# Splitting the low halves of the last sample's value pages between GpSimd and VectorE

A Trainium2 kernel in raw Bass, reviewed for correctness before it was run.

## The reference

~~~python
import math
import jax, jax.numpy as jnp
from jax import lax
import numpy as np
D_MODEL = 1024
BATCH = 1
SEQ = 256
DEPTH = 2
DEC_BATCH = 8
DEC_SEQ = 8
PAST_LEN = 2048
PAGE_SIZE = 128
HEAD_DIM = 128
DN_HEADS = 4
MOBA_HEADS = 4
DN_WIDTH = DN_HEADS * HEAD_DIM
MOBA_WIDTH = MOBA_HEADS * HEAD_DIM
MIX_WIDTH = DN_WIDTH + MOBA_WIDTH
DN_CONV = 4
DN_CHUNK = 64
MOBA_BLOCK = 256
MOBA_TOPK = 3
MOBA_QCHUNK = 32
SC_CONV = 3
FFN_CONV = 3
D_FF = 2816
N_ATT_LAYERS = (DEPTH + 1) // 2
N_CONV_LAYERS = DEPTH // 2
OFF_DN_QKV = 0
OFF_DN_Z = 3 * DN_WIDTH
OFF_DN_BETA = OFF_DN_Z + DN_WIDTH
OFF_DN_A = OFF_DN_BETA + DN_HEADS
OFF_MB_QKV = OFF_DN_A + DN_HEADS
IN_MIX_WIDTH = OFF_MB_QKV + 3 * MOBA_WIDTH
DEEPNORM_ALPHA = (2.0 * DEPTH) ** 0.25
DEEPNORM_BETA = (8.0 * DEPTH) ** -0.25
LN_EPS = 1e-5
NORM_EPS = 1e-6
NEG_INF = -1e30
kernel_name = "hybrid_gdn_moba_shortconv_step"
def layer_norm(x, g, b):
    xf = x.astype(jnp.float32)
    mu = jnp.mean(xf, -1, keepdims=True)
    var = jnp.mean(jnp.square(xf - mu), -1, keepdims=True)
    return ((xf - mu) * lax.rsqrt(var + LN_EPS) * g.astype(jnp.float32) + b.astype(jnp.float32)).astype(x.dtype)
def rms_norm(x):
    xf = x.astype(jnp.float32)
    return xf * lax.rsqrt(jnp.mean(jnp.square(xf), -1, keepdims=True) + NORM_EPS)
def l2_norm(x):
    xf = x.astype(jnp.float32)
    return xf * lax.rsqrt(jnp.sum(jnp.square(xf), -1, keepdims=True) + NORM_EPS)
def causal_dwconv(x, w, buf):
    width = w.shape[0]
    t = x.shape[1]
    xp = jnp.concatenate([buf.astype(x.dtype), x], axis=1)
    y = xp[:, 0:t] * w[0]
    for i in range(1, width):
        y = y + xp[:, i:i + t] * w[i]
    return y, xp[:, t:]
def gated_delta_rule(q, k, v, g, beta, s0):
    bsz, t, h, _ = q.shape
    c = min(DN_CHUNK, t)
    n = -(-t // c)
    pad = n * c - t
    def chunks(a):
        a = jnp.pad(a, ((0, 0), (0, pad)) + ((0, 0),) * (a.ndim - 2))
        a = a.reshape((bsz, n, c) + a.shape[2:])
        return jnp.moveaxis(a, (1, 3), (0, 2))
    qc, kc, vc, gc, bc = (chunks(a) for a in (q, k, v, g, beta))
    incl = jnp.tril(jnp.ones((c, c), bool))
    strict = jnp.tril(jnp.ones((c, c), bool), -1)
    eye = jnp.eye(c, dtype=jnp.float32)
    def step(s, inp):
        qi, ki, vi, gi, bi = inp
        gcum = jnp.cumsum(gi, -1)
        diff = gcum[..., :, None] - gcum[..., None, :]
        decay = jnp.where(incl, jnp.exp(jnp.where(incl, diff, 0.0)), 0.0)
        kb = ki * bi[..., None]
        lower = jnp.where(strict, jnp.einsum('bhid,bhjd->bhij', kb, ki) * decay, 0.0)
        tmat = lax.linalg.triangular_solve(eye + lower, jnp.broadcast_to(eye, lower.shape),
                                           left_side=True, lower=True, unit_diagonal=True)
        u = tmat @ (vi * bi[..., None])
        w = tmat @ (kb * jnp.exp(gcum)[..., None])
        v_new = u - w @ s
        intra = jnp.einsum('bhid,bhjd->bhij', qi, ki) * decay
        out = (qi * jnp.exp(gcum)[..., None]) @ s + intra @ v_new
        g_last = gcum[..., -1:]
        s = s * jnp.exp(g_last)[..., None] + jnp.einsum('bhcd,bhce->bhde', ki * jnp.exp(g_last - gcum)[..., None], v_new)
        return s, out
    s, out = lax.scan(step, s0, (qc, kc, vc, gc, bc))
    out = jnp.moveaxis(out, (0, 2), (1, 3)).reshape(bsz, n * c, h, -1)[:, :t]
    return out, s
def moba_attend(q, k_all, v_all, pos0):
    bsz, t, h, dh = q.shape
    length = k_all.shape[1]
    nb = -(-length // MOBA_BLOCK)
    pad = nb * MOBA_BLOCK - length
    kp = jnp.pad(k_all, ((0, 0), (0, pad), (0, 0), (0, 0)))
    vp = jnp.pad(v_all, ((0, 0), (0, pad), (0, 0), (0, 0)))
    kb = jnp.moveaxis(kp.reshape(bsz, nb, MOBA_BLOCK, h, dh), 3, 1)
    vb = jnp.moveaxis(vp.reshape(bsz, nb, MOBA_BLOCK, h, dh), 3, 1)
    k_mean = jnp.mean(kb.astype(jnp.float32), axis=3)
    qh = jnp.moveaxis(q, 2, 1)
    q_pos = pos0 + jnp.arange(t)
    own = q_pos // MOBA_BLOCK
    gate = jnp.einsum('bhtd,bhnd->bhtn', qh.astype(jnp.float32), k_mean)
    gate = jnp.where(jnp.arange(nb)[None, :] < own[:, None], gate, NEG_INF)
    n_sel = min(MOBA_TOPK, nb)
    _, sel = lax.top_k(gate, n_sel)
    sel_ok = jnp.arange(n_sel)[None, :] < own[:, None]
    blocks = jnp.concatenate([sel.astype(jnp.int32),
                              jnp.broadcast_to(own.astype(jnp.int32)[None, None, :, None], (bsz, h, t, 1))], -1)
    ok = jnp.concatenate([sel_ok, jnp.ones((t, 1), bool)], -1)
    r = n_sel + 1
    qc = math.gcd(t, MOBA_QCHUNK)
    nq = t // qc
    qs = jnp.moveaxis(qh.reshape(bsz, h, nq, qc, dh), 2, 0)
    bs = jnp.moveaxis(blocks.reshape(bsz, h, nq, qc, r), 2, 0)
    ps = q_pos.reshape(nq, qc)
    oks = ok.reshape(nq, qc, r)
    kflat = kb.reshape(bsz, h, nb, MOBA_BLOCK * dh)
    vflat = vb.reshape(bsz, h, nb, MOBA_BLOCK * dh)
    slopes = jnp.asarray(2.0 ** (-8.0 * np.arange(1, h + 1) / h), jnp.float32)
    scale = dh ** -0.5
    def attend(args):
        qi, bi, pi, oki = args
        idx = bi.reshape(bsz, h, qc * r, 1)
        kg = jnp.take_along_axis(kflat, idx, axis=2).reshape(bsz, h, qc, r, MOBA_BLOCK, dh)
        vg = jnp.take_along_axis(vflat, idx, axis=2).reshape(bsz, h, qc, r, MOBA_BLOCK, dh)
        s_pos = bi[..., None] * MOBA_BLOCK + jnp.arange(MOBA_BLOCK)
        dist = pi[:, None, None] - s_pos
        allowed = oki[:, :, None] & (dist >= 0)
        logits = (jnp.einsum('bhqd,bhqrsd->bhqrs', qi.astype(jnp.float32), kg.astype(jnp.float32)) * scale
                  - slopes[:, None, None, None] * dist.astype(jnp.float32))
        logits = jnp.where(allowed, logits, NEG_INF)
        p = jax.nn.softmax(logits.reshape(bsz, h, qc, r * MOBA_BLOCK), axis=-1).reshape(logits.shape)
        return jnp.einsum('bhqrs,bhqrsd->bhqd', p, vg.astype(jnp.float32)).astype(q.dtype)
    out = lax.map(attend, (qs, bs, ps, oks))
    out = jnp.moveaxis(out, 0, 2).reshape(bsz, h, t, dh)
    return jnp.moveaxis(out, 1, 2).reshape(bsz, t, h * dh)
def mix_even(x, pos0, past_kv, s0, conv0, w_in, conv_w, a_log, dt_bias, norm_w, w_out):
    bsz, t, _ = x.shape
    hcat = x @ w_in
    dn_qkv = hcat[..., OFF_DN_QKV:OFF_DN_Z]
    dn_z = hcat[..., OFF_DN_Z:OFF_DN_BETA]
    dn_b = hcat[..., OFF_DN_BETA:OFF_DN_A]
    dn_a = hcat[..., OFF_DN_A:OFF_MB_QKV]
    mb_qkv = hcat[..., OFF_MB_QKV:].reshape(bsz, t, 3, MOBA_HEADS, HEAD_DIM)
    qkv, conv_new = causal_dwconv(dn_qkv, conv_w, conv0)
    qkv = jax.nn.silu(qkv).reshape(bsz, t, 3, DN_HEADS, HEAD_DIM)
    q = l2_norm(qkv[:, :, 0]) * HEAD_DIM ** -0.5
    k = l2_norm(qkv[:, :, 1])
    v = qkv[:, :, 2].astype(jnp.float32)
    beta = jax.nn.sigmoid(dn_b.astype(jnp.float32))
    g = -jnp.exp(a_log.astype(jnp.float32)) * jax.nn.softplus(dn_a.astype(jnp.float32) + dt_bias.astype(jnp.float32))
    o_dn, s = gated_delta_rule(q, k, v, g, beta, s0.astype(jnp.float32))
    o_dn = rms_norm(o_dn) * norm_w.astype(jnp.float32) * jax.nn.silu(dn_z.reshape(bsz, t, DN_HEADS, HEAD_DIM).astype(jnp.float32))
    o_dn = o_dn.reshape(bsz, t, DN_WIDTH).astype(x.dtype)
    mq, mk, mv = mb_qkv[:, :, 0], mb_qkv[:, :, 1], mb_qkv[:, :, 2]
    if past_kv is None:
        k_all, v_all = mk, mv
    else:
        k_all = jnp.concatenate([past_kv[0].astype(mk.dtype), mk], axis=1)
        v_all = jnp.concatenate([past_kv[1].astype(mv.dtype), mv], axis=1)
    o_mb = moba_attend(mq, k_all, v_all, pos0)
    y = jnp.concatenate([o_dn, o_mb], axis=-1) @ w_out
    return y, s.astype(x.dtype), conv_new, mk, mv
def shortconv_mix(x, w_in, conv_w, buf, w_out):
    gate_b, gate_c, xh = jnp.split(x @ w_in, 3, axis=-1)
    u, buf_new = causal_dwconv(gate_c * xh, conv_w, buf)
    return (gate_b * u) @ w_out, buf_new
def conv_ffn(x, w_up, conv_w, buf, w_down):
    u, gt = jnp.split(x @ w_up, 2, axis=-1)
    uc, buf_new = causal_dwconv(u, conv_w, buf)
    return (jax.nn.gelu(uc, approximate=False) * gt) @ w_down, buf_new
def trunk(x, pos0, past_kv, dn_s0, dn_c0, sc_c0, ffn_c0, w_in_mix, dn_conv_w, dn_a_log, dn_dt_bias, dn_norm_w,
          w_out_mix, w_in_sc, sc_conv_w, w_out_sc, ln_mix_g, ln_mix_b, w_up, ffn_conv_w, w_down, ln_ffn_g, ln_ffn_b):
    ks, vs, dns, dncs, sccs, ffcs = [], [], [], [], [], []
    for layer in range(DEPTH):
        i = layer // 2
        if layer % 2 == 0:
            y, s, dnc, k_new, v_new = mix_even(x, pos0, past_kv(i), dn_s0[i], dn_c0[i], w_in_mix[i], dn_conv_w[i],
                                               dn_a_log[i], dn_dt_bias[i], dn_norm_w[i], w_out_mix[i])
            ks.append(k_new)
            vs.append(v_new)
            dns.append(s)
            dncs.append(dnc)
        else:
            y, scc = shortconv_mix(x, w_in_sc[i], sc_conv_w[i], sc_c0[i], w_out_sc[i])
            sccs.append(scc)
        x = layer_norm(DEEPNORM_ALPHA * x + y, ln_mix_g[layer], ln_mix_b[layer])
        y, ffc = conv_ffn(x, w_up[layer], ffn_conv_w[layer], ffn_c0[layer], w_down[layer])
        ffcs.append(ffc)
        x = layer_norm(DEEPNORM_ALPHA * x + y, ln_ffn_g[layer], ln_ffn_b[layer])
    return x, jnp.stack(ks), jnp.stack(vs), jnp.stack(dns), jnp.stack(dncs), jnp.stack(sccs), jnp.stack(ffcs)
def setup_inputs(seed: int = 0) -> dict:
    key = jax.random.key(seed)
    keys = iter(jax.random.split(key, 32))
    def nrm(shape, scale=1.0):
        return jax.random.normal(next(keys), shape, jnp.float32) * scale
    n_pages = PAST_LEN // PAGE_SIZE
    n_used = DEC_BATCH * n_pages
    n_pool = n_used + max(1, n_used // 4)
    kv_shape = (N_ATT_LAYERS, n_pool, PAGE_SIZE, MOBA_HEADS, HEAD_DIM)
    page_table = jax.random.permutation(next(keys), n_pool)[:n_used].reshape(DEC_BATCH, n_pages).astype(jnp.int32)
    dt = jnp.exp(jax.random.uniform(next(keys), (N_ATT_LAYERS, DN_HEADS), jnp.float32, math.log(1e-3), math.log(1e-1)))
    return {
        "x_prompt": nrm((BATCH, SEQ, D_MODEL)),
        "x_sample": nrm((DEC_BATCH, DEC_SEQ, D_MODEL)),
        "cache_k": nrm(kv_shape),
        "cache_v": nrm(kv_shape),
        "state_dn": nrm((N_ATT_LAYERS, DEC_BATCH, DN_HEADS, HEAD_DIM, HEAD_DIM), 0.1),
        "state_dn_conv": nrm((N_ATT_LAYERS, DEC_BATCH, DN_CONV - 1, 3 * DN_WIDTH)),
        "state_sc_conv": nrm((N_CONV_LAYERS, DEC_BATCH, SC_CONV - 1, D_MODEL)),
        "state_ffn_conv": nrm((DEPTH, DEC_BATCH, FFN_CONV - 1, D_FF)),
        "page_table": page_table,
        "w_in_mix": nrm((N_ATT_LAYERS, D_MODEL, IN_MIX_WIDTH), D_MODEL ** -0.5),
        "dn_conv_w": nrm((N_ATT_LAYERS, DN_CONV, 3 * DN_WIDTH), DN_CONV ** -0.5),
        "dn_a_log": jnp.log(jax.random.uniform(next(keys), (N_ATT_LAYERS, DN_HEADS), jnp.float32, 1.0, 16.0)),
        "dn_dt_bias": dt + jnp.log(-jnp.expm1(-dt)),
        "dn_norm_w": 1.0 + nrm((N_ATT_LAYERS, HEAD_DIM), 0.02),
        "w_out_mix": nrm((N_ATT_LAYERS, MIX_WIDTH, D_MODEL), DEEPNORM_BETA * MIX_WIDTH ** -0.5),
        "w_in_sc": nrm((N_CONV_LAYERS, D_MODEL, 3 * D_MODEL), D_MODEL ** -0.5),
        "sc_conv_w": nrm((N_CONV_LAYERS, SC_CONV, D_MODEL), SC_CONV ** -0.5),
        "w_out_sc": nrm((N_CONV_LAYERS, D_MODEL, D_MODEL), DEEPNORM_BETA * D_MODEL ** -0.5),
        "ln_mix_g": 1.0 + nrm((DEPTH, D_MODEL), 0.02),
        "ln_mix_b": nrm((DEPTH, D_MODEL), 0.02),
        "w_up": nrm((DEPTH, D_MODEL, 2 * D_FF), D_MODEL ** -0.5),
        "ffn_conv_w": nrm((DEPTH, FFN_CONV, D_FF), FFN_CONV ** -0.5),
        "w_down": nrm((DEPTH, D_FF, D_MODEL), DEEPNORM_BETA * D_FF ** -0.5),
        "ln_ffn_g": 1.0 + nrm((DEPTH, D_MODEL), 0.02),
        "ln_ffn_b": nrm((DEPTH, D_MODEL), 0.02),
    }
def reference(x_prompt, x_sample, cache_k, cache_v, state_dn, state_dn_conv, state_sc_conv, state_ffn_conv, page_table,
              w_in_mix, dn_conv_w, dn_a_log, dn_dt_bias, dn_norm_w, w_out_mix, w_in_sc, sc_conv_w, w_out_sc,
              ln_mix_g, ln_mix_b, w_up, ffn_conv_w, w_down, ln_ffn_g, ln_ffn_b):
    bp = x_prompt.shape[0]
    dt = x_prompt.dtype
    dn0 = jnp.zeros((N_ATT_LAYERS, bp, DN_HEADS, HEAD_DIM, HEAD_DIM), dt)
    dnc0 = jnp.zeros((N_ATT_LAYERS, bp, DN_CONV - 1, 3 * DN_WIDTH), dt)
    scc0 = jnp.zeros((N_CONV_LAYERS, bp, SC_CONV - 1, D_MODEL), dt)
    ffc0 = jnp.zeros((DEPTH, bp, FFN_CONV - 1, D_FF), dt)
    y_prompt, k_p, v_p, dn_p, dnc_p, scc_p, ffc_p = trunk(
        x_prompt, 0, lambda i: None, dn0, dnc0, scc0, ffc0, w_in_mix, dn_conv_w, dn_a_log, dn_dt_bias, dn_norm_w,
        w_out_mix, w_in_sc, sc_conv_w, w_out_sc, ln_mix_g, ln_mix_b, w_up, ffn_conv_w, w_down, ln_ffn_g, ln_ffn_b)
    db, n_pages = page_table.shape
    past_len = n_pages * PAGE_SIZE
    def past_kv(i):
        kp = cache_k[i, page_table].reshape(db, past_len, MOBA_HEADS, HEAD_DIM)
        vp = cache_v[i, page_table].reshape(db, past_len, MOBA_HEADS, HEAD_DIM)
        return kp, vp
    y_sample, k_s, v_s, dn_s, dnc_s, scc_s, ffc_s = trunk(
        x_sample, past_len, past_kv, state_dn, state_dn_conv, state_sc_conv, state_ffn_conv, w_in_mix, dn_conv_w,
        dn_a_log, dn_dt_bias, dn_norm_w, w_out_mix, w_in_sc, sc_conv_w, w_out_sc, ln_mix_g, ln_mix_b, w_up,
        ffn_conv_w, w_down, ln_ffn_g, ln_ffn_b)
    return (y_prompt, y_sample, k_p, v_p, k_s, v_s, dn_p, dn_s, dnc_p, dnc_s, scc_p, scc_s, ffc_p, ffc_s)
_drawn_inputs = setup_inputs
def setup_inputs(seed=0):
    import zlib
    import numpy as np
    out = dict(_drawn_inputs(seed))
    spreads = {}
    factors = {'dn_norm_w': 8.0, 'cache_v': 2.867}
    for name, (base, spread) in spreads.items():
        noise = np.random.default_rng([zlib.crc32(name.encode()), seed]).standard_normal(out[name].shape)
        drawn = base * np.exp(spread * noise) if base else spread * noise
        out[name] = __import__('jax').numpy.asarray(drawn.astype(out[name].dtype))
    for name, factor in factors.items():
        out[name] = (out[name] * factor).astype(out[name].dtype)
    return out
~~~

## The kernel before

This version passed the check below.

Parts that the change does not touch are left out, as marked.

~~~python
from contextlib import ExitStack
import concourse.bass as bass
from concourse import mybir
F32 = mybir.dt.float32
F32R = mybir.dt.float32r
I32 = mybir.dt.int32
ALU = mybir.AluOpType
ACT = mybir.ActivationFunctionType
AX = mybir.AxisListType
P = 128
D = 1024
KD = D // P
SEQ, NB, NT = 256, 8, 8
SMP = NB * NT
TOK = SEQ + SMP
H, HD = 4, 128
PAST, PAGE, POOL = 2048, 128, 160
NPG = PAST // PAGE
BLK = 256
NBLK = PAST // BLK
TOPK = 3
DFF = 2816
KF = DFF // P
DNW = 3 * H * HD
ALPHA = 4.0 ** 0.25
SCALE = HD ** -0.5
LN_EPS, NORM_EPS = 1e-5, 1e-6
NEG = -1e30
SLOPES = [2.0 ** (-8.0 * (h + 1) / H) for h in range(H)]
TILES = [(0, 128), (128, 128), (256, 64)]
WD = 356
WF = 348
LD, LF = 344, 336
SLOT_MIX, SLOT_OUT, SLOT_FFN, SLOT_DOWN, SLOT_SC = 7, 2, KF // 2, 6, 6
S_MIX = 0
S_OUT = S_MIX + SLOT_MIX
S_UP = [S_OUT + SLOT_OUT]
S_DOWN = [S_UP[0] + SLOT_FFN]
S_SC = S_DOWN[0] + SLOT_DOWN
S_SCO = S_SC + SLOT_SC
S_UP.append(S_SCO + SLOT_OUT)
S_DOWN.append(S_UP[1] + SLOT_FFN)
S_END = S_DOWN[1] + SLOT_DOWN
CREDIT = 4
PA_DN, PA_SC, PA_LMG, PA_LMB, PA_NW, PA_N = 0, 48, 72, 88, 104, 105
PB_F, PB_LFG, PB_LFB, PB_N = 0, 66, 82, 98
PC_N = 66
SEMS = """
params_in xtok_in hist_in wba_in pt_in raw_in k_in0 k_in1 v_in0 v_in1 s0_in0 stores
hi_done lo_done chunk_done rel_act conv_step
kT_mm kT_hi kT_lo q_fp q_hi q_lo s_mm biased summed own_mm own_biased row shifted p_exp pT_mm pT_hi pT_lo recip
v_hi v_lo v_mm o_row o_mm o_hi o_lo
gelu_done h_done hh_done hid_ready sc_prod
pe_step act_step dve_step pool_step
""".split()
class Steps:
    def __init__(self, sem, names):
        self.sem, self.names, self.made = sem, names, []
        self.value = {n: i + 1 for i, n in enumerate(names)}
    def up(self, ins, name):
        self.made.append(name)
        assert self.names[len(self.made) - 1] == name, (name, len(self.made))
        ins.then_inc(self.sem, 1)
    def wait(self, eng, name):
        eng.wait_ge(self.sem, self.value[name])
STEPS = {
    "pe": """
xT0 xT1 xT2 xT3 xT4 xT5 xT6 xT7 parT histT ba dntail0 dntail1 dntail2 ss0 ss1 ss2 ss3 ss4 ss5 ss6 ss7 cum0 kk0 tok0
cum1 kk1 cum2 tok1 kk2 tok2 invw0 invw1 invw2 ksT invw3 invw4 invw5 ks2 invu3 invu4 invu5 invw6 invw7 invw8 invu6
invu7 invu8 invw9 invw10 invu9 invu10 invw11 invw12 invu11 invu12 invw13 invw14 invu13 invu14 invw15 invw16 invu15
invu16 vn0 vn2 o0 st0 o2 ks1 stS0 vn1 stS1 o1 st1 stS2 stS3 oss0 oss1 oss2 oss3 kvT0 kvT1 kvT2 ps0 ps1 kvT3 kvT4 kvT5
pT0 pT1 pT2 po0 po1 f0_hist mean0 stat0 f0_tail0 f0_tail1 f0_tail2 f0_tail3 f0_tail4 f0_tail5 mean1 stat1
sc_hist sc_tail0 sc_tail1 f1_hist mean2 stat2 f1_tail0 f1_tail1 f1_tail2 f1_tail3 f1_tail4 f1_tail5 mean3 stat3 yT0
# ... lines 74 to 115 left out
def trunk_program(nc, a, o):
    ctx = ExitStack()
    with ctx:
        def sb(name, shape, dt=F32, stack=ctx):
            return stack.enter_context(nc.sbuf_tensor(name, shape, dt))
        s = {n: ctx.enter_context(nc.semaphore(n)) for n in SEMS}
        bank = [ctx.enter_context(nc.psum_tensor(f"bank{i}", [P, 512], F32)) for i in range(8)]
# ... lines 123 to 184 left out
        s3 = ExitStack()
        vring = sb("vring", [P, 2, 4, 512], stack=s3)
        sbias = sb("sbias", [P, 2, 576], stack=s3)
        keyb = sb("keyb", [P, 512], stack=s3)
# ... lines 189 to 223 left out
        PE, AC, DV, PO = step["pe"], step["act"], step["dve"], step["pool"]
        spares = [0, 0, 0]
        def spare(e):
            spares[e] += 1
            return scrap[:, e, spares[e] - 1:spares[e]]
        def t4(x, n=P):
            return x.rearrange("p (h c) -> p h c", h=H)
        def tri(t):
            return (upper[:], lower[:]) if t < 2 else (upper8[:], lower8[:])
        def mid(x, n):
            return x.rearrange("p (a c) -> p a c", a=1).to_broadcast([x.shape[0], n, x.shape[1]])
        def last(x, n):
            return x.rearrange("p (c a) -> p c a", a=1).to_broadcast([x.shape[0], x.shape[1], n])
        def gate(i, t, n=P):
            return gates[0:n, i, 4 * t:4 * t + 4]
        B_, X_, NX, L1, EB, BETA, G_, GC, EGC, NBE, KD_, GL, EGL = range(13)
        T_ = [tP[:, 0, :], tP[:, 1, :], tS[:]]
        TT = [ttP[:, 0, :], ttP[:, 1, :], ttS[:]]
        L_ = [lP[:, 0, :], lP[:, 1, :], lS[:]]
        IN = [inP[:, 0, :], inP[:, 1, :], inS[:]]
# ... lines 244 to 254 left out
        INV = [(l, t) for l in range(7) for t in range(3) if t < 2 or l < 3]
        smp = sc0[:, 3328:4096].rearrange("p (c w) -> p c w", w=SMP)
        def head(c, t):
            return qk3[:, c, 128 * t:128 * t + 128] if t < 2 else smp[:, c, :]
        def weight(i):
            return raw[:, bass.ds(i % 2 * (KD * 512), KD * 512)].rearrange("p (k c) -> p k c", c=512)
        def vec(pack, row):
            return par[:, pack, row:row + 1]
        par2 = par[:, :, :].rearrange("p a c -> p (a c)")
        l2n = sc0[:, 0:8 * LD].rearrange("p (c w) -> p c w", w=LD)
        vr = vring[:, :, :, :].rearrange("p a j c -> p (a j c)")
        pl0 = vr[:, 0:512].rearrange("p (h c) -> p h c", h=H)
        pl1 = vr[:, 512:1536].rearrange("p (h c) -> p h c", h=H)
        pT = vr[:, 1536:3072]
        PROMPT = {1: "kv0", 3: "scores", 5: "kv1", 10: "turn", 13: "values"}
        vh = hi[:, 1].rearrange("p k c -> p (k c)").rearrange("p (w j c) -> p w j c", w=2, c=512)
        vl = lo[:, 1].rearrange("p k c -> p (k c)").rearrange("p (w j c) -> p w j c", w=2, c=512)
        UNITS, VUNITS = 16, 8
        ALL, VALL = NB * UNITS, NB * VUNITS
        VALUES = {8: (1, 0), 10: (1, 1), 12: (1, 2), 14: (1, 3), 0: (2, 4), 2: (2, 5), 4: (2, 6), 5: (2, 7)}
        ROUND_V = {5: (1, 0), 7: (1, 1), 9: (1, 2), 11: (1, 3), 13: (1, 4), 15: (1, 5), 1: (2, 6), 3: (2, 7)}
        def place(page):
            return page % 4 * 4 + page // 4
        def after(eng, sem, value):
            if not isinstance(value, int) or value > 0:
                eng.wait_ge(s[sem], value)
        last2 = acc[:, :]
        mbh = mb[:, :].rearrange("p (c w) -> p c w", w=TOK)
        CONV = [48, 48 + 3 * KF + 3 * KD]
        REL = [32, 32 + KF + KD]
        TAIL_BANK = (4, 7, 6)
        REL_SC, CONV_SC = 32 + KF, 48 + 3 * KF
        def hraw_y(t):
            return cb[0:TILES[t][1], D * t:D * t + D]
        block = ctx.enter_context(nc.Block())
        @block.sync
        def _(sp_):
            w_mix = a["w_in_mix"][0].rearrange("(k p) c -> p k c", p=P)
            w_out = a["w_out_mix"][0].rearrange("(k p) c -> p k c", p=P)
            w_sc = a["w_in_sc"][0].rearrange("(k p) c -> p k c", p=P)
            w_so = a["w_out_sc"][0].rearrange("(k p) c -> p k c", p=P)
            def slot_free(n):
                sp_.wait_ge(s["lo_done"], 2 * (n - 1))
                sp_.wait_ge(s["raw_in"], 32 * n)
            def load_whole(n, src, nk=KD):
                sp_.dma_start(weight(n)[:, 0:nk, :], src).then_inc(s["raw_in"], 32)
            sp_.dma_start(ptab[:, :], a["page_table"].rearrange("(a b) n -> a (b n)", a=1)).then_inc(s["pt_in"], 16)
            sp_.dma_start(xtok[:, 0:2, :], a["x_prompt"][0].rearrange("(t p) d -> p t d", p=P)).then_inc(s["xtok_in"], 16)
            sp_.dma_start(xtok[0:SMP, 2, :], a["x_sample"].rearrange("b t d -> (b t) d")).then_inc(s["xtok_in"], 16)
            for n in range(SLOT_MIX):
                if n == 1:
                    sp_.wait_ge(s["raw_in"], 32)
                if n > 1:
                    slot_free(n)
                c0 = 512 * n if n < 4 else 2056 + 512 * (n - 4)
                load_whole(n, w_mix[:, :, c0:c0 + 512])
            slot_free(S_OUT)
            load_whole(S_OUT, w_out[:, :, 0:512])
            DV.wait(sp_, "stS3")
            AC.wait(sp_, "oT1")
            DV.wait(sp_, "pages")
            def load_pages(ring, cache, landed, n):
                words = [sp_.value_load(pair[0:1, 2 * n + j:2 * n + j + 1], min_val=0, max_val=POOL * POOL - 1)
                         for j in range(2)]
                for j, w in enumerate(words):
                    for u, x in enumerate((w % POOL, w // POOL)):
                        sp_.dma_start(ring[:, n % 2, 2 * j + u, :], cache[bass.ds(x, 1)].rearrange("o p h d -> (o p) (h d)"))\
                           .then_inc(s[f"{landed}{n % 2}"], 16)
            for n in range(4 * NB + 5):
                if n < 4 * NB:
                    after(sp_, "kT_mm", 4 * n - 4)
                    load_pages(kring, a["cache_k"][0], "k_in", n)
                if n == 5:
                    PE.wait(sp_, "po1")
                if n >= 5:
                    after(sp_, "v_lo", 2 * (n - 5) - 2)
                    load_pages(vring, a["cache_v"][0], "v_in", n - 5)
            sp_.wait_ge(s["stores"], 16 * 11)
            slot_free(S_OUT + 1)
            load_whole(S_OUT + 1, w_out[:, :, 512:1024])
            def feed_forward(layer):
                w_up = a["w_up"][layer].rearrange("(k p) c -> p k c", p=P)
                w_dn = a["w_down"][layer].rearrange("(k p) c -> p k c", p=P)
                with sp_.Fori(0, SLOT_FFN) as i:
                    slot_free(i + S_UP[layer])
                    w = weight(i + S_UP[layer])
                    sp_.dma_start(w[:, :, 0:256], w_up[:, :, bass.ds(i * 256, 256)]).then_inc(s["raw_in"], 16)
                    sp_.dma_start(w[:, :, 256:512], w_up[:, :, bass.ds(i * 256 + DFF, 256)]).then_inc(s["raw_in"], 16)
                with sp_.Fori(0, 2) as i:
                    for k in range(3):
                        n = 3 * i + (S_DOWN[layer] + k)
                        nk = min(KD, KF - KD * k)
                        slot_free(n)
                        load_whole(n, w_dn[:, KD * k:KD * k + nk, bass.ds(i * 512, 512)], nk)
            feed_forward(0)
            with sp_.Fori(0, 4) as i:
                slot_free(i + S_SC)
                w = weight(i + S_SC)
                sp_.dma_start(w[:, :, 0:256], w_sc[:, :, bass.ds(i * 256 + D, 256)]).then_inc(s["raw_in"], 16)
                sp_.dma_start(w[:, :, 256:512], w_sc[:, :, bass.ds(i * 256 + 2 * D, 256)]).then_inc(s["raw_in"], 16)
            with sp_.Fori(0, 2) as i:
                slot_free(i + (S_SC + 4))
                load_whole(i + (S_SC + 4), w_sc[:, :, bass.ds(i * 512, 512)])
            with sp_.Fori(0, SLOT_OUT) as i:
                slot_free(i + S_SCO)
                load_whole(i + S_SCO, w_so[:, :, bass.ds(i * 512, 512)])
            feed_forward(1)
        @block.gpsimd
        def _(pool):
# ... lines 364 to 374 left out
            PAR = [(a["dn_conv_w"].rearrange("l k (c p) -> (l k c) p", p=P), 0, PA_DN, 48),
# ... lines 376 to 426 left out
            link(pool.tensor_sub(back[:], iof[0:32, 384:401], back[:]))
            link(pool.tensor_scalar(ownb[:], c128[:, 0:120], 56.0, None, ALU.subtract))
            link(pool.tensor_sub(ownb[:], ownb[:], back[:, NPG:NPG + 1].to_broadcast([32, 120])))
            link(pool.tensor_scalar(iof[0:32, 0:120], ownb[:], 0.0, NEG, ALU.is_gt, ALU.mult))
# ... lines 431 to 452 left out
                    if INV[n - 2][0] == 0:
                        DV.wait(pool, f"inv{n - 2}")
                x = t4(lmb[n % 2][0:sz, 0:H * sz])
                PO.up(pool.tensor_tensor(x, t4(L_[t]), mid(bdiff[0:sz, l, 0:sz], H), ALU.mult), f"lm{n}")
            AC.wait(pool, "decay2")
            PE.wait(pool, "ksT")
            for h in range(H):
                x = s0[:, NB * h:NB * h + NB, :]
                PO.up(pool.tensor_tensor(x, x, last(eglS[:, NB * h:NB * h + NB], HD), ALU.mult), f"s0g{h}")
            DV.wait(pool, "state1")
            pool.dma_start(o["dn_p"][0, 0].rearrange("h d v -> d h v"), t4(spr[:, :])).then_inc(s["stores"], 16)
            for h in range(H):
                DV.wait(pool, f"stS{h}")
                pool.dma_start(o["dn_s"][0, :, h].rearrange("b d v -> d b v"), s0[:, NB * h:NB * h + NB, :])\
                    .then_inc(s["stores"], 16)
            DV.wait(pool, "keyb")
            for kv, (op, os_) in enumerate((("k_p", "k_s"), ("v_p", "v_s"))):
                AC.wait(pool, f"kvtok{3 * kv + 2}")
                pool.dma_start(o[op][0, 0].rearrange("(t p) h d -> p t (h d)", p=P), kvtok[:, kv, 0:2, :]).then_inc(s["stores"], 16)
                pool.dma_start(o[os_][0].rearrange("b t h d -> (b t) (h d)"), kvtok[0:SMP, kv, 2, :]).then_inc(s["stores"], 16)
            for n in range(VALL):
                w = n % 2
                pool.wait_ge(s["v_hi"], n + 1)
                pool.tensor_tensor(vl[:, w], vring[:, n // 2 % 2, 2 * w:2 * w + 2, :], vh[:, w], ALU.subtract)\
                    .then_inc(s["v_lo"], 1)
            def accumulate(n):
                for m in range(1, KD - 2):
                    DV.wait(pool, f"r{n}_{m}")
                    if m > 1:
                        PO.wait(pool, f"accs{n}_{m - 1}")
                    PO.up(pool.tensor_tensor(lnt[:, 0, :], xres[:, 0, :] if m == 1 else lnt[:, 0, :], xres[:, m, :],
                                             ALU.add), f"accs{n}_{m}")
                    if m == 1:
                        AC.wait(pool, f"sq{n}_0")
                        PO.up(pool.tensor_copy(lnt[:, 1, :], sq[:, 0, :]), f"accq{n}_0")
                    AC.wait(pool, f"sq{n}_{m}")
                    PO.wait(pool, f"accq{n}_{m - 1}")
                    PO.up(pool.tensor_tensor(lnt[:, 1, :], lnt[:, 1, :], sq[:, m % 2, :], ALU.add), f"accq{n}_{m}")
            def normed_lo(n):
                for m in range(KD):
                    AC.wait(pool, f"lnh{n}_{m}")
                    PO.up(pool.tensor_tensor(xl[:, m, :], xres[:, m, :], xh[:, m, :], ALU.subtract), f"x{n}_{m}")
            cb3 = cb[:, :].rearrange("p (c w) -> p c w", w=WF)
            def history(name, src, n):
                pool.dma_start(rows[32:48, 0:P * n], src.rearrange("b k c -> (b k) c")).then_inc(s["hist_in"], 16)
                PO.up(pool.memset(cb3[:, 0:n, 0:2], 0.0), f"{name}_zero")
            def tails(name, n, op, os_):
# ... lines 500 to 508 left out
                pool.dma_start(os_.rearrange("b k c -> (b k) c"), rows[2:18, 0:P * n]).then_inc(s["stores"], 16)
            pool.wait_ge(s["o_hi"], NB)
            pool.wait_ge(s["o_lo"], NB)
            pool.wait_ge(s["stores"], 16 * 11)
            history("f0", a["state_ffn_conv"][0], KF)
# ... lines 514 to 540 left out
        def _(act):
            def copy(out, in_):
                return act.activation(out, in_, ACT.Copy)
            def split_hi(n, p):
                act.wait_ge(s["raw_in"], 32 * n + 32)
# ... lines 546 to 588 left out
            def to_heads(i):
                return lambda j: copy(mbh[:, 4 * i + j, :], bank[j][:, 0:TOK]).then_inc(s["rel_act"], 1)
            def l2_logs(cs):
                for c in cs:
# ... lines 593 to 711 left out
            def queries(b):
                act.wait_ge(s["q_fp"], b + 1)
                copy(qph[:, b % 2], qpf[:, b % 2]).then_inc(s["q_hi"], 1)
            def v_hi(n):
                act.wait_ge(s[f"v_in{n // 2 % 2}"], 64 * (n // 4 + 1))
                after(act, "v_mm", n - 1)
                copy(vh[:, n % 2], vring[:, n // 2 % 2, 2 * (n % 2):2 * (n % 2) + 2, :]).then_inc(s["v_hi"], 1)
            def exponentials(c):
                act.wait_ge(s["shifted"], c + 1)
# ... lines 721 to 733 left out
            def out_rows(d):
                act.wait_ge(s["v_mm"], VUNITS * d + VUNITS)
                act.wait_ge(s["recip"], d + 1)
                after(act, "o_mm", d)
                act.activation(orow[:, :], bank[5][0:SMP, :], ACT.Identity, scale=rinv[:, 2 * (d % 2) + 1:2 * (d % 2) + 2])\
                   .then_inc(s["o_row"], 1)
            def out_hi(d):
                act.wait_ge(s["o_mm"], d + 1)
                copy(xh[:, 4:8, SEQ + NT * d:SEQ + NT * d + NT], bank[6][:, 0:32].rearrange("p (h t) -> p h t", h=H))\
                    .then_inc(s["o_hi"], 1)
            act.preload_act_table(ACT.Exp)
            prompt(0)
# ... lines 746 to 748 left out
            for b in range(NB + 2):
                for u in range(UNITS):
# ... lines 751 to 764 left out
                    if u == 13 and b < NB - 1:
                        queries(b + 1)
            act.wait_ge(s["v_mm"], VALL)
            split_hi(S_OUT, 1)
            def square(n, m):
# ... lines 770 to 875 left out
        def _(dve):
# ... lines 877 to 1014 left out
            for n, (l, t) in enumerate(INV):
# ... lines 1016 to 1022 left out
                else:
                    PE.wait(dve, f"invu{n}")
                    off = 256 if t == 2 else 0
                    tt(T_[t], T_[t], bank[u][0:sz, 0:H * sz], ALU.subtract)
                    DV.up(tt(TT[t], TT[t], bank[v][0:sz, off:off + H * sz], ALU.subtract), f"inv{n}")
                if (l, t) == (0, 2):
                    PE.wait(dve, "ks2")
# ... lines 1030 to 1067 left out
            def prompt(u):
# ... lines 1069 to 1075 left out
                if u == 3:
                    AC.wait(dve, "mixh_done")
                    DV.up(tt(xl[:, 0:4, :], oT, xh[:, 0:4, :], ALU.subtract), "mixl_done")
                if u == 4:
                    PE.wait(dve, "ps0")
# ... lines 1081 to 1102 left out
                if u == 2:
                    for g in range(NPG):
                        ins = dve.tensor_scalar(keyb[32 * (g // 4):32 * (g // 4) + 32, PAGE * (g % 4):PAGE * (g % 4) + PAGE],
                                                c128[:, :], back[:, g:g + 1], slope[:, 0:1], ALU.subtract, ALU.mult)
                    DV.up(ins, "keyb")
                if u == 15:
                    for t in range(2):
                        AC.wait(dve, f"poh{t}")
                        DV.up(tt(xl[:, 4:8, 128 * t:128 * t + 128], t4(bank[5 + t][:, :]),
                                 xh[:, 4:8, 128 * t:128 * t + 128], ALU.subtract), f"pol{t}")
                    AC.wait(dve, "voh")
                    DV.up(tt(vol[:, :], kvtok[0:SMP, 1, 2, :], voh[:, :], ALU.subtract), "vol")
            DV.up(dve.memset(qpf[:, :, :, :], 0.0), "rowc0")
            dve.memset(pen[:, NBLK:NBLK + 1], 0.0)
# ... lines 1117 to 1130 left out
            def kT_lo(n):
                dve.wait_ge(s["kT_hi"], n + 1)
                tt(kTl[:, n % 3, :], bank[n % 3][:, :], kTh[:, n % 3, :], ALU.subtract).then_inc(s["kT_lo"], 1)
            def queries(b):
                after(dve, "own_mm", b - 1)
                for h in range(H):
                    ins = dve.tensor_copy(qpf[:, b % 2, h, NT * h:NT * h + NT],
                                          mb[:, TOK * h + SEQ + NT * b:TOK * h + SEQ + NT * b + NT])
                ins.then_inc(s["q_fp"], 1)
            def queries_lo(b):
                dve.wait_ge(s["q_hi"], b + 1)
                tt(qpl[:, b % 2], qpf[:, b % 2], qph[:, b % 2], ALU.subtract).then_inc(s["q_lo"], 1)
            def bias(b, g):
                dve.wait_ge(s["s_mm"], b * UNITS + (4 * g + 4))
                after(dve, "p_exp", b - 1)
                q = slice(32 * g, 32 * g + 32)
                dve.scalar_tensor_tensor(out=sbias[q, b % 2, 0:512], in0=bank[3 + g % 2][0:32, :], scalar=SCALE,
# ... lines 1148 to 1163 left out
            def ranks(c):
                A, B = [rk[:, i, :].rearrange("p (n m) -> p n m", m=NBLK) for i in range(2)]
# ... lines 1166 to 1172 left out
            def shifts(c):
                link(dve.tensor_scalar(pen[:, 0:NBLK], rank[:, :], TOPK - 0.5, NEG, ALU.is_gt, ALU.mult))
                link(tt(bmax[:, :], bmax[:, :], pen[:, :], ALU.add))
                link(dve.tensor_reduce(r1[:, 0:1], bmax[:, :], AX.X, ALU.max))
                after(dve, "p_exp", c)
                for g in range(4):
                    tt(shift[32 * g:32 * g + 32, 0:2], pen[:, 2 * g:2 * g + 2], r1[:, 0:1].to_broadcast([32, 2]), ALU.subtract)
                tt(shift[0:32, 2:3], pen[:, NBLK:NBLK + 1], r1[:, 0:1], ALU.subtract).then_inc(s["shifted"], 1)
            def turned(c):
                dve.wait_ge(s["pT_hi"], c + 1)
                tt(pTs[:, 0:NPG, 1, :], bank[6][:, :].rearrange("p (j r) -> p j r", r=32), pTs[:, 0:NPG, 0, :], ALU.subtract)
                tt(pTs[0:SMP, NPG, 1, :], bank[7][0:SMP, 64:96], pTs[0:SMP, NPG, 0, :], ALU.subtract).then_inc(s["pT_lo"], 1)
            def reciprocals(c):
                x = 2 * (c % 2)
                dve.wait_ge(s["pT_mm"], c + 1)
                link(dve.tensor_reduce(rinv[:, x:x + 1], bank[7][0:SMP, 96:100], AX.X, ALU.add))
                dve.reciprocal(rinv[:, x + 1:x + 2], rinv[:, x:x + 1]).then_inc(s["recip"], 1)
            def out_lo(d):
                dve.wait_ge(s["o_hi"], d + 1)
                x = slice(SEQ + NT * d, SEQ + NT * d + NT)
                tt(xl[:, 4:8, x], bank[6][:, 0:32].rearrange("p (h t) -> p h t", h=H), xh[:, 4:8, x], ALU.subtract)\
                    .then_inc(s["o_lo"], 1)
            prompt(0)
            queries(0)
            queries_lo(0)
            kT_lo(0)
            kT_lo(1)
            for b in range(NB + 2):
                for u in range(UNITS):
                    if b * UNITS + u + 2 < ALL:
                        kT_lo(b * UNITS + u + 2)
                    if b == 0 and u:
                        prompt(u)
                    if 1 <= b <= NB:
                        if u == 0:
                            bias(b - 1, 3)
                            sums(b - 1, 3)
                        if u == 1:
                            maxima(b - 1)
                        if u == 2:
                            ranks(b - 1)
                        if u == 3:
                            shifts(b - 1)
                        if u == 7:
                            turned(b - 1)
                        if u == 8:
                            reciprocals(b - 1)
                    if b < NB:
                        g, at = divmod(u - 4, 4)
                        if g >= 0 and at == 0:
                            bias(b, g)
                        if g >= 0 and at == 1:
                            sums(b, g)
                        if u == 15:
                            own_bias(b)
                    if u == 10 and 2 <= b:
                        out_lo(b - 2)
                    if b < NB - 1:
                        if u == 12:
                            queries(b + 1)
                        if u == 14:
                            queries_lo(b + 1)
                    if b == NB and u == 5:
                        split_lo(S_OUT, 0)
            split_lo(S_OUT, 1)
            def residual(n, m, slot):
                chunk(slot, m % 4)
                DV.up(dve.scalar_tensor_tensor(out=xres[:, m, :], in0=xres[:, m, :], scalar=ALPHA, in1=bank[m % 4][:, 0:TOK],
                                               op0=ALU.mult, op1=ALU.add), f"r{n}_{m}")
            def norm(n, following):
                PE.wait(dve, f"mean{n}")
                DV.up(dve.tensor_copy(lnt[:, 4, :], bank[4][:, 0:TOK]), f"mean{n}")
                AC.wait(dve, f"msq{n}")
                PE.wait(dve, f"stat{n}")
                DV.up(tt(lnt[:, 3, :], bank[5][:, 0:TOK], lnt[:, 2, :], ALU.subtract), f"vara{n}")
                DV.wait(dve, f"vara{n}")
                DV.up(dve.tensor_scalar(lnt[:, 3, :], lnt[:, 3, :], 0.0, LN_EPS, ALU.max, ALU.add), f"var{n}")
                for m in range(KD):
                    ins = tt(xres[:, m, :], xres[:, m, :], lnt[:, 4, :], ALU.subtract)
                DV.up(ins, f"centred{n}")
                DV.wait(dve, f"centred{n}")
                AC.wait(dve, f"rstd{n}")
                for m in range(KD):
                    if m >= 2:
                        AC.wait(dve, f"ln{n}_{m - 2}")
                    DV.up(tt(hraw[:, m % 2, :], xres[:, m, :], lnt[:, 3, :], ALU.mult), f"t2_{n}_{m}")
# ... lines 1259 to 1293 left out
            def padded(x):
                return x.rearrange("p (b s) -> p b s", s=10)[:, :, 0:NT]
            def feed_forward(layer):
                base = S_UP[layer]
                w0 = P + PB_F if layer == 0 else 2 * P
                with dve.Fori(0, SLOT_FFN) as i:
# ... lines 1300 to 1311 left out
                    for j in (0, 1):
                        dve.wait_ge(s["hh_done"], 2 * i + (KF * layer + j + 1))
                        tt(hl[:, bass.ds(2 * i + j, 1), :], hraw[:, j:j + 1, :], hh[:, bass.ds(2 * i + j, 1), :], ALU.subtract)\
                            .then_inc(s["hid_ready"], 1)
                    split_lo(i + (base + 1), 1)
# ... lines 1317 to 1339 left out
            for i in range(2):
                n = S_SC + 4 + i
                for j in range(4):
# ... lines 1343 to 1352 left out
                    AC.wait(dve, f"sch{m}")
                    DV.up(tt(hl[:, m, :], hraw[:, m % 2, :], hh[:, m, :], ALU.subtract), f"schl{m}")
                split_lo(n + 1, 1)
            DV.up(dve.memset(spare(1), 0.0), "sc_gated")
# ... lines 1357 to 1363 left out
        def _(pe):
            def mm(out, lhsT, rhs, start=True, stop=True, **kw):
                return pe.matmul(out, lhsT, rhs, start=start, stop=stop, **kw)
            PO.wait(pe, "ident_done")
            PO.wait(pe, "const1")
            pe.wait_ge(s["xtok_in"], 32)
            for k in range(KD):
                if k >= 4:
                    DV.wait(pe, f"xres{k - 4}")
                for t, (at, n) in enumerate(TILES):
                    ins = pe.transpose(bank[k % 4][:, at:at + n], xtok[0:n, t, P * k:P * k + P], ident[0:n, 0:n])
                    if t == 0 and k < CREDIT:
                        ins.then_inc(s["chunk_done"], 1)
                PE.up(ins, f"xT{k}")
# ... lines 1378 to 1387 left out
            def project(n, xa, xb, nk, free, ready, k0=0, start=True, stop=True, panels=(0, 1), w0=0, ends=True):
                for p in panels:
                    pe.wait_ge(s["lo_done"], 2 * n + (p + 1))
                    for k in range(nk):
                        if p == 0:
                            ready(k0 + k)
                        for j in (2 * p, 2 * p + 1):
                            if start and k == 0:
                                free(j)
                            c = j % 2
                            out = bank[j][:, 0:TOK]
                            w, v = hi[:, p, w0 + k, P * c:P * c + P], lo[:, p, w0 + k, P * c:P * c + P]
                            mm(out, w, xa[:, k0 + k, :], start and k == 0, False)
                            mm(out, w, xb[:, k0 + k, :], False, False)
                            ins = mm(out, v, xa[:, k0 + k, :], False, stop and k == nk - 1)
                            if ends and k == nk - 1:
                                ins.then_inc(s["chunk_done"], 1)
            def mix_slot(i, **kw):
# ... lines 1406 to 1480 left out
            BK = ((0, 1, 2), (3, 4, 5), (6, 7, 7))
# ... lines 1482 to 1612 left out
            def transpose(n):
                b, h = divmod(n, H)
                if h == 0:
                    pe.wait_ge(s[f"k_in{b % 2}"], 64 * (b // 2 + 1))
                after(pe, "kT_lo", n - 2)
                for j in range(4):
                    ins = pe.transpose(bank[n % 3][:, P * j:P * j + P], kring[:, b % 2, j, P * h:P * h + P], ident[:, :])
                ins.then_inc(s["kT_mm"], 1)
            def score(n):
# ... lines 1622 to 1624 left out
                if h == 0:
                    after(pe, "summed", g - 1)
                out = bank[3 + g % 2][0:32, :]
                mm(out, qph[:, x, h, :], kTh[:, n % 3, :], h == 0, False)
                mm(out, qpl[:, x, h, :], kTh[:, n % 3, :], False, False)
                mm(out, qph[:, x, h, :], kTl[:, n % 3, :], False, h == H - 1).then_inc(s["s_mm"], 1)
            def own_scores(b):
                after(pe, "recip", b)
                after(pe, "pT_lo", b)
                for h in range(H):
                    ins = mm(bank[7][0:32, 0:SMP], qpf[:, b % 2, h, :], mbh[:, 4 + h, SEQ:TOK], h == 0, h == H - 1)
                ins.then_inc(s["own_mm"], 1)
            def turn(c):
                pe.wait_ge(s["p_exp"], c + 1)
                pe.wait_ge(s["own_biased"], c + 1)
                after(pe, "o_lo", c - 1)
                for j in range(4):
                    pe.transpose(bank[6][:, P * j:P * j + P], prob[:, P * j:P * j + P], ident[:, :])
                pe.transpose(bank[7][0:SMP, 64:96], prob[0:32, 512:576], ident[0:32, 0:32])
                mm(bank[7][0:SMP, 96:100], fold[:, :], dn[:, :]).then_inc(s["pT_mm"], 1)
            def values(n):
                d, w = divmod(n, VUNITS)
                if w == 0:
                    after(pe, "o_row", d)
                    pe.wait_ge(s["pT_lo"], d + 1)
                pe.wait_ge(s["v_lo"], n + 1)
                for j in range(2):
                    page = 2 * w + j
                    mm(bank[5][0:64, :], pTs[:, place(page), :, :].rearrange("p u r -> p (u r)"), vh[:, n % 2, j, :], page == 0,
                       False)
                    ins = mm(bank[5][0:32, :], pTs[:, place(page), 0, :], vl[:, n % 2, j, :], False, False)
                if w == VUNITS - 1:
                    mm(bank[5][0:32, :], pTs[0:SMP, NPG, 0, :], vol[:, :], False, False)
                    ins = mm(bank[5][0:64, :], pTs[0:SMP, NPG, :, :].rearrange("p u r -> p (u r)"), voh[:, :], False, True)
                ins.then_inc(s["v_mm"], 1)
            def outputs_of(d):
                pe.wait_ge(s["o_row"], d + 1)
                pe.wait_ge(s["pT_lo"], min(d + 2, NB))
                after(pe, "o_lo", d)
                for h in range(H):
                    ins = mm(bank[6][:, NT * h:NT * h + NT], orow[:, P * h:P * h + P], fold[0:SMP, NT * h:NT * h + NT])
                ins.then_inc(s["o_mm"], 1)
            transpose(0)
            transpose(1)
            for b in range(NB + 2):
                for u in range(UNITS):
                    n = b * UNITS + u
                    if n + 2 < ALL:
                        transpose(n + 2)
                    if n < ALL:
                        score(n)
                    if b == 0 and u in PROMPT:
                        prompt(PROMPT[u])
                    if u in VALUES and 0 <= b - VALUES[u][0] < NB:
                        if (b, u) == (1, 8):
                            DV.wait(pe, "vol")
                        values((b - VALUES[u][0]) * VUNITS + VALUES[u][1])
                    if u == 6 and 1 <= b <= NB:
                        if b == 1:
                            DV.wait(pe, "pol1")
                        turn(b - 1)
                    if u == 9 and 2 <= b:
                        outputs_of(b - 2)
                    if u == 14 and b < NB:
                        own_scores(b)
                    if (b, u) == (NB, 1):
# ... lines 1691 to 1720 left out
            def feed_forward(layer, n):
# ... lines 1722 to 1730 left out
                for i in range(2):
                    for k in range(3):
                        if i == 0 and k:
                            tails(f"f{layer}", KF, range(3 * k - 3, 3 * k))
                        nk = min(KD, KF - KD * k)
# ... lines 1736 to 1741 left out
            def out_proj(base, xa, xb, ready, n, free0, between):
# ... lines 1743 to 1746 left out
                stats(n)
            pe.wait_ge(s["o_lo"], NB)
            project(S_OUT, xh, xl, 4, nothing, nothing, 4, False, True, (0,), 4)
            project(S_OUT, xh, xl, KD, nothing, nothing, panels=(1,))
# ... lines 1751 to 1782 left out
_INS = ["x_prompt", "x_sample", "cache_k", "cache_v", "state_dn", "state_dn_conv", "state_sc_conv", "state_ffn_conv",
        "page_table", "w_in_mix", "dn_conv_w", "dn_a_log", "dn_dt_bias", "dn_norm_w", "w_out_mix", "w_in_sc", "sc_conv_w",
        "w_out_sc", "ln_mix_g", "ln_mix_b", "w_up", "ffn_conv_w", "w_down", "ln_ffn_g", "ln_ffn_b"]
_OUTS = [("y_p", (1, SEQ, D)), ("y_s", (NB, NT, D)), ("k_p", (1, 1, SEQ, H, HD)), ("v_p", (1, 1, SEQ, H, HD)),
# ... lines 1787 to 1789 left out
def kernel(**inputs):
# ... lines 1791 to 1795 left out
    a = {n: nc.dram_tensor(n, x.shape, mybir.dt.from_np(x.dtype), kind="ExternalInput").ap() for n, x in arrays.items()}
    o = {n: nc.dram_tensor(n, shape, F32, kind="ExternalOutput").ap() for n, shape in _OUTS}
    trunk_program(nc, a, o)
    r = run(nc, [arrays], core_ids=[0])
    return tuple(r.results[0][n] for n, _ in _OUTS)
~~~

## The change

In the paged-attention loop every value page pair is split into a high part by ScalarE and a low part by GpSimd, and TensorE multiplies both. The change hands the odd units of the last sequence (`n >= VALL - VUNITS and n % 2 == 1`) to VectorE, so that the tail of the loop no longer waits on GpSimd alone. VectorE counts on its own semaphore, `v_lo_dve`, and the helper `lo_ready` turns "units 0 to n are done" into one threshold per producer. VectorE makes each of its low parts one round after ScalarE's matching high part in `ROUND_V`.

~~~diff
--- before.py
+++ after.py
@@ -48,9 +48,9 @@
 SEMS = """
 params_in xtok_in hist_in wba_in pt_in raw_in k_in0 k_in1 v_in0 v_in1 s0_in0 stores
 hi_done lo_done chunk_done rel_act conv_step
 kT_mm kT_hi kT_lo q_fp q_hi q_lo s_mm biased summed own_mm own_biased row shifted p_exp pT_mm pT_hi pT_lo recip
-v_hi v_lo v_mm o_row o_mm o_hi o_lo
+v_hi v_lo v_lo_dve v_mm o_row o_mm o_hi o_lo
 gelu_done h_done hh_done hid_ready sc_prod
 pe_step act_step dve_step pool_step
 """.split()
 class Steps:
@@ -272,8 +272,14 @@
         UNITS, VUNITS = 16, 8
         ALL, VALL = NB * UNITS, NB * VUNITS
         VALUES = {8: (1, 0), 10: (1, 1), 12: (1, 2), 14: (1, 3), 0: (2, 4), 2: (2, 5), 4: (2, 6), 5: (2, 7)}
         ROUND_V = {5: (1, 0), 7: (1, 1), 9: (1, 2), 11: (1, 3), 13: (1, 4), 15: (1, 5), 1: (2, 6), 3: (2, 7)}
+        def lo_by_dve(n):
+            return n >= VALL - VUNITS and n % 2 == 1
+        def lo_ready(eng, n):
+            dve_made = sum(lo_by_dve(i) for i in range(n + 1))
+            after(eng, "v_lo", n + 1 - dve_made)
+            after(eng, "v_lo_dve", dve_made)
         def place(page):
             return page % 4 * 4 + page // 4
         def after(eng, sem, value):
             if not isinstance(value, int) or value > 0:
@@ -326,9 +332,9 @@
                     load_pages(kring, a["cache_k"][0], "k_in", n)
                 if n == 5:
                     PE.wait(sp_, "po1")
                 if n >= 5:
-                    after(sp_, "v_lo", 2 * (n - 5) - 2)
+                    lo_ready(sp_, 2 * (n - 5) - 3)
                     load_pages(vring, a["cache_v"][0], "v_in", n - 5)
             sp_.wait_ge(s["stores"], 16 * 11)
             slot_free(S_OUT + 1)
             load_whole(S_OUT + 1, w_out[:, :, 512:1024])
@@ -470,8 +476,10 @@
                 AC.wait(pool, f"kvtok{3 * kv + 2}")
                 pool.dma_start(o[op][0, 0].rearrange("(t p) h d -> p t (h d)", p=P), kvtok[:, kv, 0:2, :]).then_inc(s["stores"], 16)
                 pool.dma_start(o[os_][0].rearrange("b t h d -> (b t) (h d)"), kvtok[0:SMP, kv, 2, :]).then_inc(s["stores"], 16)
             for n in range(VALL):
+                if lo_by_dve(n):
+                    continue
                 w = n % 2
                 pool.wait_ge(s["v_hi"], n + 1)
                 pool.tensor_tensor(vl[:, w], vring[:, n // 2 % 2, 2 * w:2 * w + 2, :], vh[:, w], ALU.subtract)\
                     .then_inc(s["v_lo"], 1)
@@ -1191,8 +1199,12 @@
                 dve.wait_ge(s["o_hi"], d + 1)
                 x = slice(SEQ + NT * d, SEQ + NT * d + NT)
                 tt(xl[:, 4:8, x], bank[6][:, 0:32].rearrange("p (h t) -> p h t", h=H), xh[:, 4:8, x], ALU.subtract)\
                     .then_inc(s["o_lo"], 1)
+            def v_lo(n):
+                dve.wait_ge(s["v_hi"], n + 1)
+                w = n % 2
+                tt(vl[:, w], vring[:, n // 2 % 2, 2 * w:2 * w + 2, :], vh[:, w], ALU.subtract).then_inc(s["v_lo_dve"], 1)
             prompt(0)
             queries(0)
             queries_lo(0)
             kT_lo(0)
@@ -1233,8 +1245,12 @@
                         if u == 14:
                             queries_lo(b + 1)
                     if b == NB and u == 5:
                         split_lo(S_OUT, 0)
+                    if u and u - 1 in ROUND_V:
+                        n = (b - ROUND_V[u - 1][0]) * VUNITS + ROUND_V[u - 1][1]
+                        if n < VALL and lo_by_dve(n):
+                            v_lo(n)
             split_lo(S_OUT, 1)
             def residual(n, m, slot):
                 chunk(slot, m % 4)
                 DV.up(dve.scalar_tensor_tensor(out=xres[:, m, :], in0=xres[:, m, :], scalar=ALPHA, in1=bank[m % 4][:, 0:TOK],
@@ -1646,9 +1662,9 @@
                 d, w = divmod(n, VUNITS)
                 if w == 0:
                     after(pe, "o_row", d)
                     pe.wait_ge(s["pT_lo"], d + 1)
-                pe.wait_ge(s["v_lo"], n + 1)
+                lo_ready(pe, n)
                 for j in range(2):
                     page = 2 * w + j
                     mm(bank[5][0:64, :], pTs[:, place(page), :, :].rearrange("p u r -> p (u r)"), vh[:, n % 2, j, :], page == 0,
                        False)
~~~

## The check

The check is the build for the chip, then a run in the instruction-level simulator with its race detector on. The run must end, and the outputs must be finite and agree with the reference within bounds. The ways it can end:

A. it passes
B. a data race: two accesses to the same memory (SBUF, PSUM or DRAM) that nothing orders, a PSUM bank conflict among them
C. a semaphore race: a wait that different increments can meet, or an increment or clear that is not ordered with a wait and can change what the wait sees
D. deadlock or hang: instructions wait on each other for ever, whether the build finds the cycle, the simulator stops, or the run times out
E. NaN or inf turns up in an output or on the way
F. wrong values: finite, but they differ from the reference by more than the check allows
G. a read of memory that was never written or still holds another tile's data, or an access out of bounds
H. the build refuses the kernel: no space, an operand or instruction that the hardware rules do not allow, or a check of the builder such as low-precision accumulation
I. the chip stops the program with an error

## The review, before the run

Constants: `UNITS = 16`, `VUNITS = 8`, `VALL = 64`. `lo_by_dve` is true for n = 57, 59, 61 and 63. GpSimd skips those four and makes the other 60.

**Thresholds in `lo_ready`.**
- For n = 57 they are `v_lo` >= 57 and `v_lo_dve` >= 1. GpSimd units 0..56 give 57.
- For n = 60 they are 59 and 2; for n = 63 they are 60 and 4. These match the intended split.
- In the loader, `lo_ready(sp_, 2 * (n - 5) - 3)` equals the old count of `2 * (n - 5) - 2`. For n = 5 and 6 both thresholds are at most zero, so there is no wait. The largest argument is 59, giving 58 and 2.
- Each semaphore has one producer that works in order, so no wait can be met by the wrong increment.

**Buffers.**
- `vring`: refilled after both low-part counts, and each low part follows its `v_hi`. Safe.
- `vh[:, n % 2]`: ScalarE overwrites it after `after(act, "v_mm", n - 1)`. TensorE's unit n-2 has then run, and it had waited for the low part of n-2 from either engine. Safe.
- `vl[:, n % 2]`: VectorE waits for `v_hi` >= n + 1, which ScalarE raises only after `v_mm` >= n - 1. The previous reader and the previous GpSimd writer of that half are therefore ordered. Safe.
- `split_lo(S_OUT, 1)` reuses `lo[:, 1]` after the loop. ScalarE's `act.wait_ge(s["v_mm"], VALL)` stands before the matching high split. Safe.

**Shapes and numerics.** `vl[:, w]`, the `vring` slice and `vh[:, w]` are the operands GpSimd used, each [128, 2, 512]. The subtraction is the same, and the visible `kT_lo` already subtracts into a low-part buffer on VectorE. One more semaphore still fits.

**Does VectorE issue every unit?** This is the place that deserves the least trust. The trigger is `if u and u - 1 in ROUND_V`, inside `for u in range(UNITS)`, so u runs from 0 to 15.
- n = 57, w = 1: `ROUND_V[7] = (1, 1)`, so b = 8, u = 8. Issued.
- n = 59, w = 3: `ROUND_V[11] = (1, 3)`, so b = 8, u = 12. Issued.
- n = 61, w = 5: `ROUND_V[15] = (1, 5)`, which needs u = 16. The loop has no such u. At the next b, u = 0 gives key -1, and the guard `if u` excludes it anyway. Never issued.
- n = 63, w = 7: `ROUND_V[3] = (2, 7)`, so b = 9, u = 4. Issued.

VectorE therefore has three increments in program order, for 57, 59 and 63, while four are expected. GpSimd skips 61 as well, so nobody makes it.

**What happens then.** TensorE reaches `values(61)` at b = 9, u = 2 (`2: (2, 5)`) and waits for `v_lo_dve` >= 3. The third increment could come only from `v_lo(63)`, which starts with `dve.wait_ge(s["v_hi"], n + 1)`, that is `v_hi` >= 64.

ScalarE's `v_hi(63)` first waits for `v_mm` >= 62, and the 62nd increment belongs to `values(61)` itself. TensorE waits for VectorE, VectorE for ScalarE, and ScalarE for TensorE. Even without this ring, `values(63)` would need `v_lo_dve` >= 4, which is never reached.

**Does anything fail earlier?** `v_hi(57)` needs `v_mm` >= 56, met by `values(55)` at b = 8, u = 5. `v_lo(57)` follows `reciprocals(7)` in the same round, so `out_rows` is not held up. `v_hi(59)` needs 58, met at u = 10. `v_hi(62)` needs 61, met by `values(60)` at b = 9, u = 0, whose thresholds 59 and 2 are both reached. The last loads need at most 58 and 2. Everything up to unit 60 proceeds, and no unordered access shows up before the stop.

The wait keeps the stale `vl` half from being multiplied, so wrong values cannot appear first.

Chances: A 2%, B 1%, C 1%, D 94%, E 0.5%, F 0.5%, G 0.5%, H 0.4%, I 0.1%.

Forecast: D

## The result

The version deadlocked.

~~~text
DeadlockException: Deadlock detected!
simulate(): machine quiescent with 26 timeline(s) still parked — deadlock:
  core 0 I-11016: parked on DeviceAcquire { device: Engine { engine: PE, component: WAIT_STAGE }, role: OTHER, parts: DeviceParts { mask: 65535, mode: 0 } }
  core 0 I-11016: parked on SemWait { wait: SyncWait { sync_type: semaphore, id: 137, ant_name: Some("v_lo_dve"), wait_mode: sem_ge_imm, wait_value: Some(3), wait_reg: None }, receive_overhead_ns: 29 }
  core 0 I-11017: parked on DeviceAcquire { device: Engine { engine: PE, component: WAIT_STAGE }, role: OTHER, parts: DeviceParts { mask: 65535, mode: 0 } }
  core 0 I-11018: parked on DeviceAcquire { device: Engine { engine: PE, component: WAIT_STAGE }, role: OTHER, parts: DeviceParts { mask: 65535, mode: 0 } }
  core 0 I-11019: parked on DeviceAcquire { device: Engine { engine: PE, component: WAIT_STAGE }, role: OTHER, parts: DeviceParts { mask: 65535, mode: 0 } }
  core 0 I-11021: parked on DeviceAcquire { device: Engine { engine: PE, component: WAIT_STAGE }, role: OTHER, parts: DeviceParts { mask: 65535, mode: 0 } }
  core 0 I-13832: parked on SemWait { wait: SyncWait { sync_type: semaphore, id: 113, ant_name: Some("lo_done"), wait_mode: sem_ge_reg, wait_value: None, wait_reg: Some("SP_tmp_3097") }, receive_overhead_ns: 0 }
  core 0 I-3788: parked on SemWait { wait: SyncWait { sync_type: semaphore, id: 141, ant_name: Some("o_hi"), wait_mode: sem_ge_imm, wait_value: Some(8), wait_reg: None }, receive_overhead_ns: 8 }
  core 0 I-5100: parked on SemWait { wait: SyncWait { sync_type: semaphore, id: 138, ant_name: Some("v_mm"), wait_mode: sem_ge_imm, wait_value: Some(62), wait_reg: None }, receive_overhead_ns: 8 }
  core 0 I-5103: parked on DeviceAcquire { device: Engine { engine: Activation, component: WAIT_STAGE }, role: OTHER, parts: DeviceParts { mask: 65535, mode: 0 } }
  core 0 I-7221: parked on SemWait { wait: SyncWait { sync_type: semaphore, id: 135, ant_name: Some("v_hi"), wait_mode: sem_ge_imm, wait_value: Some(64), wait_reg: None }, receive_overhead_ns: 7 }
  core 0 I-7223: parked on DeviceAcquire { device: Engine { engine: DVE, component: WAIT_STAGE }, role: OTHER, parts: DeviceParts { mask: 65535, mode: 0 } }
  core 0 I-7225: parked on DeviceAcquire { device: Engine { engine: DVE, component: WAIT_STAGE }, role: OTHER, parts: DeviceParts { mask: 65535, mode: 0 } }
  core 0 I-7227: parked on DeviceAcquire { device: Engine { engine: DVE, component: WAIT_STAGE }, role: OTHER, parts: DeviceParts { mask: 65535, mode: 0 } }
[cut]
~~~

## The repair

A later version passed the same check. Against the failing version:

~~~diff
--- before.py
+++ after.py
@@ -1240,20 +1240,20 @@
                     if u == 10 and 2 <= b:
                         out_lo(b - 2)
                     if b < NB - 1:
                         if u == 12:
                             queries(b + 1)
                         if u == 14:
                             queries_lo(b + 1)
                     if b == NB and u == 5:
                         split_lo(S_OUT, 0)
-                    if u and u - 1 in ROUND_V:
-                        n = (b - ROUND_V[u - 1][0]) * VUNITS + ROUND_V[u - 1][1]
+                    if u in ROUND_V:
+                        n = (b - ROUND_V[u][0]) * VUNITS + ROUND_V[u][1]
                         if n < VALL and lo_by_dve(n):
                             v_lo(n)
             split_lo(S_OUT, 1)
             def residual(n, m, slot):
                 chunk(slot, m % 4)
                 DV.up(dve.scalar_tensor_tensor(out=xres[:, m, :], in0=xres[:, m, :], scalar=ALPHA, in1=bank[m % 4][:, 0:TOK],
                                                op0=ALU.mult, op1=ALU.add), f"r{n}_{m}")
             def norm(n, following):
                 PE.wait(dve, f"mean{n}")
~~~

## Why

The fault is the trigger in VectorE's loop: `if u and u - 1 in ROUND_V`, followed by `n = (b - ROUND_V[u - 1][0]) * VUNITS + ROUND_V[u - 1][1]`. It places each low part one round after the round listed in `ROUND_V`. But `for u in range(UNITS)` ends at u = 15, and nothing carries the delay into the next b.

`lo_by_dve(n)` is true for n = 57, 59, 61 and 63.
- 57 has key 7, so it is issued at b = 8, u = 8.
- 59 has key 11, so it is issued at b = 8, u = 12.
- 63 has key 3, so it is issued at b = 9, u = 4.
- 61 has key 15 (`15: (1, 5)`) and would need b = 8, u = 16, a trip that does not exist. At u = 0 of the next b the guard `if u` skips the test.

GpSimd skips 61 too, through `if lo_by_dve(n): continue`. No engine makes that low part. `lo_ready` computes its thresholds from `lo_by_dve` alone, so it still counts it.

Order of events on each engine:
- TensorE runs `values(60)` at b = 9, u = 0, which brings `v_mm` to 61. At b = 9, u = 2 it reaches `values(61)`, whose `lo_ready(pe, n)` asks for `v_lo_dve` >= 3. The count is 2, from 57 and 59. This is the message's `"v_lo_dve"` wait with value 3.
- ScalarE reaches `v_hi(63)`, which waits through `after(act, "v_mm", n - 1)`, that is 62. Only `values(61)` can give the 62nd increment. This is the `"v_mm"` wait with value 62.
- VectorE's next low part in code order after 59 is `v_lo(63)`, which begins with `dve.wait_ge(s["v_hi"], n + 1)`. This is the `"v_hi"` wait with value 64. Its increment would be the third on `v_lo_dve`, but it comes after the wait.

So TensorE waits for VectorE, VectorE for ScalarE, and ScalarE for TensorE. The root is the missing unit, not the ring: with only three increments, `values(63)` could never have seen the four it needs.

GpSimd's wait on `"o_hi"` for 8 is downstream: it has left its loop and wants the last sequence's output. The loader's wait on `"lo_done"` against a register fits the first trip of `feed_forward(0)`. There `slot_free` asks for 2 × (9 − 1) = 16, and the sixteenth panel is `split_lo(S_OUT, 1)`, after VectorE's loop. The message does not print that register's value.

The repair replaces the trigger with `if u in ROUND_V:` and drops the `- 1` from both index expressions. Unit 57 then falls at b = 8, u = 7, 59 at u = 11, 61 at u = 15, and 63 at b = 9, u = 3, so all four increments exist.

The earlier placement closes no new ring:
- `v_lo(57)` needs `v_hi` >= 58, hence `v_mm` >= 56, met by `values(55)` at b = 8, u = 5.
- `v_lo(59)` needs `v_mm` >= 58, met by `values(57)` at b = 8, u = 10, whose own low part VectorE issued at u = 7.
- `v_lo(61)` needs `v_mm` >= 60, met by `values(59)` at b = 8, u = 14, whose own low part VectorE issued at u = 11.
- `v_lo(63)` needs `values(61)`, whose low part VectorE has already issued.

This is a cure: the missing work is done, and no wait was weakened. Those are the only lines of the repair. A version that keeps the one-round delay but carries it into the next b should also work; not run.

What the evidence leaves open is whether either placement makes the tail of the loop faster, since no timing is shown.

## On a chip

The fault would also hang a chip: the increment for unit 61 is in no engine's instruction stream, so the waits can never be met. This rests on the code, and on the Trainium skill's "Debugging Trainium Hangs", which names an unsatisfiable set of semaphore waits as a cause of hangs at kernel level.

## The review in hindsight

The review was right, and the deciding step was checking the issue side separately from the threshold side. Its count of `lo_ready` had come out clean ("for n = 63 they are 60 and 4"), which shows only that the waits match `lo_by_dve`. It then listed the trip at which VectorE issues each of the four units and found that unit 61 "needs u = 16. The loop has no such u."

It also named the three waits of the ring, which the tool later printed among others: `v_lo_dve` >= 3, `v_mm` >= 62 and `v_hi` >= 64. It further showed that `values(63)` could not have passed even without the ring, which separates the root from the symptom.

Its closing of the earlier waits, up to `values(60)`, agrees with where the machine stopped. No flaw in its steps shows against the result.

## What to carry to other kernels

When work is split between two engines by a predicate, list for every item the exact trip at which its new owner issues it; thresholds computed from the predicate prove nothing about the issue side. When a schedule table is read with an offset such as `u - 1`, test its last key against the loop's bound, because a delayed item falls off the end unless it is carried into the next outer trip. In a deadlock report, compare the largest value that any wait on the parked semaphore asks for with the number of increments the code actually emits, before following the ring of waiters; here that is 4 against 3, while the unmet value alone, 3, would have shown no shortage.
